# A change to a kernel

A Trainium2 kernel in Tile. Each change is traced through the code before it is run; then its result is given, and at the end why.

## The inputs

From the reference program:

~~~python
D_MODEL = 1024
BATCH = 1
SEQ = 4096
DEPTH = 1
CHUNK = 64
Q_BLOCK = 128
FOX_HEADS = 8
FOX_HEAD_DIM = 64
FOX_WIDTH = FOX_HEADS * FOX_HEAD_DIM
RET_HEADS = 4
RET_HEAD_DIM = 128
RET_WIDTH = RET_HEADS * RET_HEAD_DIM
D_MIX = FOX_WIDTH + RET_WIDTH
SPLIT_SIZES = [FOX_WIDTH, FOX_WIDTH, FOX_WIDTH, FOX_WIDTH, FOX_HEADS, RET_WIDTH, RET_WIDTH, RET_WIDTH, RET_WIDTH]
D_IN = sum(SPLIT_SIZES)
ROPE_BASE = 10000.0
NORM_EPS = 1e-6
GN_EPS = 1e-5
kernel_name = "hybrid_fox_retention_block"
_drawn_inputs = setup_inputs
def setup_inputs(seed: int = 0) -> dict:
    key = jax.random.key(seed)
    kx, kg1, kin, kfb, kout, kg2 = jax.random.split(key, 6)
    x = jax.random.normal(kx, (BATCH, SEQ, D_MODEL), jnp.float32)
    pre_norm_gain = 1.0 + 0.02 * jax.random.normal(kg1, (DEPTH, D_MODEL), jnp.float32)
    w_in = jax.random.normal(kin, (DEPTH, D_MODEL, D_IN), jnp.float32) * (D_MODEL ** -0.5)
    fox_forget_bias = jnp.linspace(1.0, 6.0, FOX_HEADS, dtype=jnp.float32)[None, :] + 0.01 * jax.random.normal(kfb, (DEPTH, FOX_HEADS), jnp.float32)
    w_out = jax.random.normal(kout, (DEPTH, D_MIX, D_MODEL), jnp.float32) * (D_MIX ** -0.5)
    post_norm_gain = 1.0 + 0.02 * jax.random.normal(kg2, (DEPTH, D_MODEL), jnp.float32)
    return {"x": x, "pre_norm_gain": pre_norm_gain, "w_in": w_in, "fox_forget_bias": fox_forget_bias, "w_out": w_out, "post_norm_gain": post_norm_gain}
def setup_inputs(seed=0):
    import zlib
    import numpy as np
    out = dict(_drawn_inputs(seed))
    spreads = {}
    factors = {}
    for name, (base, spread) in spreads.items():
        noise = np.random.default_rng([zlib.crc32(name.encode()), seed]).standard_normal(out[name].shape)
        drawn = base * np.exp(spread * noise) if base else spread * noise
        out[name] = __import__('jax').numpy.asarray(drawn.astype(out[name].dtype))
    for name, factor in factors.items():
        out[name] = (out[name] * factor).astype(out[name].dtype)
    return out
~~~

## The kernel

This version passes the check below. Parts that the changes do not touch are left out, as marked.

~~~python
import math
from contextlib import ExitStack
import concourse.bass as bass
import concourse.tile as tile
from concourse import mybir
from concourse._compat import with_exitstack
F32 = mybir.dt.float32
F32R = mybir.dt.float32r
F16 = mybir.dt.float16
BF16 = mybir.dt.bfloat16
AF = mybir.ActivationFunctionType
ALU = mybir.AluOpType
AX = mybir.AxisListType
D = 1024
KT = 8
FH = 8
RH = 4
NEG = -1.0e30
NORM_EPS = 1e-6
GN_EPS = 1e-5
# ... lines 21 to 26 stand in the diff
    tc: tile.TileContext,
    x: bass.AP,
    pre_gain: bass.AP,
    w_in: bass.AP,
    fbias: bass.AP,
    w_out: bass.AP,
    post_gain: bass.AP,
    rope: bass.AP,
    cst: bass.AP,
    chunk_decay,
    out: bass.AP,
):
    nc = tc.nc
    S = x.shape[1]
    NT = S // 128
    NB = S // 512
    x2 = x[0]
    w2 = w_in[0]
# ... lines 45 to 51 stand in the diff
    cnt = [0]
    def SB(tag, shape, dt=F32):
        cnt[0] += 1
        return sbp.tile(shape, dt, tag=tag, name=f"{tag}_{cnt[0]}", bufs=BUFS.get(tag, 1))
    def PS(tag):
        cnt[0] += 1
        return psp.tile([128, 512], F32, tag=tag, name=f"{tag}_{cnt[0]}", bufs=BUFS[tag])
    def DR(name, shape, dt=F32):
        return drp.tile(shape, dt, tag=name, name=name)
    def f32(ap):
        return ap.bitcast(F32)
    def mm(o, lhsT, rhs, start, stop):
# ... lines 64 to 82 stand in the diff
        nc.vector.tensor_scalar(out=o, in0=a, scalar1=s1, scalar2=s2, op0=op0, op1=op1)
    def stt(o, a, s, b, op0, op1):
        nc.vector.scalar_tensor_tensor(out=o, in0=a, scalar=s, in1=b, op0=op0, op1=op1)
    XT = DR("XT", [NB, KT, 128, 2, 512])
    QL = [DR(f"QL{h}", [2, 64, S]) for h in range(FH)]
    KL = [DR(f"KL{h}", [2, 64, S]) for h in range(FH)]
    CK = DR("CK", [3, FH, S])
    ZO = DR("ZO", [3, 512])
    VD = [DR(f"VD{g}", [4, 128, NT, 129], F16) for g in range(2)]
    ZD = [DR(f"ZD{g}", [4, 128, NT, 64]) for g in range(2)]
    MX = [DR(f"MX{b}", [KT, 128, 4, 128]) for b in range(NB)]
    NC1 = 256 + RH * 128 + 2 * RH
    csb = SB("csb", [128, NC1])
    tri = csb[:, 0:128]
    idf = csb[:, 128:256]
    dpt = csb[:, 256 : 256 + RH * 128].rearrange("p (h i) -> p h i", h=RH)
    kdec = csb[:, 256 + RH * 128 : 256 + RH * 128 + RH]
    epsp = csb[:, 256 + RH * 128 + RH : NC1]
    idb = SB("idb", [128, 128], BF16)
    maskT = SB("maskT", [128, 128], BF16)
    maskM = SB("maskM", [128, 128], BF16)
    gain = SB("gain", [128, KT])
    fbb = SB("fbb", [128, FH])
    wff = SB("wff", [128, KT, FH])
    nhalf = SB("nhalf", [128, 4])
    onesr = SB("onesr", [1, 128])
    vsc = [SB(f"vsc{g}", [128, 2]) for g in range(2)]
    state = [SB(f"state{h}", [128, 5, 128]) for h in range(2)]
    def setup():
        dma(gain, pre_gain[0].rearrange("(k p) -> p k", p=128))
        dma(csb, cst[:, 0:NC1])
    def setup2():
        dma(wff, w2[:, 2048 : 2048 + FH].rearrange("(k p) e -> p k e", p=128))
        dma(fbb, fbias[0:1, :].to_broadcast([128, FH]))
        nc.vector.memset(nhalf, -0.5)
        nc.vector.memset(onesr, 1.0)
        mk = SB("s2", [128, 2, 128])
        dma(mk, cst[:, NC1 : NC1 + 256].rearrange("p (a i) -> p a i", a=2))
        zo = SB("s2", [3, 512])
        nc.vector.memset(zo, 1.0)
        nc.vector.memset(zo[0:1], 0.0)
        dma(ZO, zo)
        on = SB("s2", [FH, 512])
        nc.vector.memset(on, 1.0)
        for b in range(NB):
            dma(CK[0, :, b * 512 : (b + 1) * 512], on)
        nc.vector.tensor_copy(out=idb, in_=idf)
# ... lines 130 to 136 stand in the diff
            dma(raw, src[:, :, (g % 2) * 256 : (g % 2) * 256 + 256])
        else:
            dma(raw, wo2[k * 128 : (k + 1) * 128, :].rearrange("p (s c) -> p s c", s=4))
        return raw
    def w_split(g, k, raw):
        wt = SB("w", [128, 2, 1024 + FH], F32R)
        r = raw.rearrange("p s c -> p (s c)")
        if g == 4:
            nc.scalar.copy(out=wt[:, 0, 0:1024], in_=r)
            tt(wt[:, 1, 0:1024], r, f32(wt[:, 0, 0:1024]), ALU.subtract)
            return wt
        if g == 0:
            parts = [(r[:, 0:768], 0, 768), (wff[:, k, :], 768, 776), (r[:, 768:1024], 776, 1032)]
        else:
            parts = [(r, 0, 1024)]
        gk = gain[:, k : k + 1]
        for src, a, b in parts:
            nc.scalar.activation(out=wt[:, 0, a:b], in_=src, func=AF.Copy, scale=gk)
            stt(wt[:, 1, a:b], src, gk, f32(wt[:, 0, a:b]), ALU.mult, ALU.subtract)
        return wt
    def v_scale(g, W):
        mk = SB("sm", [128, KT])
        for k in range(KT):
            nc.vector.tensor_reduce(out=mk[:, k : k + 1], in_=f32(W[k][:, 0, 512:768]), axis=AX.X, op=ALU.max, apply_absolute_value=True)
        m1 = SB("sm", [128, 1])
        nc.vector.tensor_reduce(out=m1, in_=mk, axis=AX.X, op=ALU.max)
        p = PS("gen")
        nc.tensor.transpose(p[0:1, 0:128], m1, idf)
        m2 = SB("sm", [1, 1])
        nc.vector.tensor_reduce(out=m2, in_=p[0:1, 0:128], axis=AX.X, op=ALU.max)
        ts(m2, m2, 1e-30, 1.0 / 32.0, ALU.max, ALU.mult)
        p2 = PS("gen")
        mm(p2[:, 0:1], onesr, m2, True, True)
        nc.vector.tensor_copy(out=vsc[g][:, 1:2], in_=p2[:, 0:1])
        nc.vector.reciprocal(out=vsc[g][:, 0:1], in_=vsc[g][:, 1:2])
        ts(vsc[g][:, 0:1], vsc[g][:, 0:1], 0.5, None, ALU.mult, ALU.bypass)
    def a_load(b, i):
        xs = []
        for t in (2 * i, 2 * i + 1):
            xt_ = SB("s4", [128, D])
# ... lines 177 to 201 stand in the diff
    def a_k(b, xs, i, k, X):
        if i == 0:
            X.append(SB("xt" if b % 2 == 0 else "kc", [128, 2, 512], F32R))
        o = X[k]
        p = PS("gen")
        for t in range(2):
# ... lines 208 to 216 stand in the diff
        return o
    def unit(outs, lhs, rhss):
        for k in range(KT):
            for i, (pw, px) in enumerate(PASSES):
                for o, r in zip(outs, rhss):
                    mm(o, lhs(k, pw, px), r(k, pw, px), k == 0 and i == 0, k == KT - 1 and i == 2)
            yield k
    def unit_T(W, X, col, p):
        return unit([p], lambda k, pw, px: W[k][:, pw, col : col + 128], [lambda k, pw, px: X[k][:, px, :]])
    def unit_N(W, X, t, cols, ps):
        return unit(
            ps,
            lambda k, pw, px: X[k][:, px, t * 128 : (t + 1) * 128],
# ... lines 230 to 271 stand in the diff
        e = SB("sm", [128, n])
# ... lines 273 to 295 stand in the diff
                nc.vector.tensor_copy(out=c[:, sl], in_=p[0:FH, sl])
# ... lines 297 to 307 stand in the diff
        raws = [w_raw(0, 0)]
# ... lines 309 to 363 stand in the diff
        def __init__(self, g):
            self.g = g
            self.W, self.X, self.raws = [], [], []
# ... lines 367 to 378 stand in the diff
    def group_blocks(G):
        X = G.X
        for b in range(NB):
            nX = []
            def hook(k, b=b, nX=nX):
                if b + 1 < NB:
                    nX.append(xt_load(b + 1, k))
                else:
                    nxt_group[G.g].pre(k)
            yield b, X, hook
            G.done = b + 1
            X = nX
    def fill_f1():
        G = f1
        G.finish_pre()
        W = G.W
        yield 10000.0
        v_scale(1, W)
        for b, X, hook in group_blocks(G):
            for j in range(4):
# ... lines 399 to 405 stand in the diff
                for k in unit_N(W, X, t, ((512, 1024),), [p]):
# ... lines 407 to 434 stand in the diff
            psc.rearrange("p (c i) -> p c i", c=4),
# ... lines 436 to 502 stand in the diff
                    p = PS("gen")
# ... lines 504 to 520 stand in the diff
    chunk_list = [(h, c) for h in range(FH) for c in range(NB)]
    need_f1 = [lambda n: None]
    def load_chunk(h, c):
        if h >= 4:
            need_f1[0](c + 1)
        kc = SB("kc", [128, 2, 512], F32R)
        sl = slice(c * 512, (c + 1) * 512)
        dma(f32(kc[:, 0, :]), KL[h].rearrange("w p t -> (w p) t")[:, sl])
        dma(f32(kc[0:3, 1, :]), CK[:, h, sl])
        dma(f32(kc[3:67, 1, :]), KL[h][0, :, sl])
        vt = SB("vt", [128, 4, 129], F16)
        dma(vt, VD[h // 4][h % 4, :, 4 * c : 4 * c + 4, :])
        chunks[h, c] = (kc, vt)
    xqs = {}
    lqs = {}
    def load_x(n):
        if n >= len(items):
            return
        h, qb = items[n]
        if h >= 4:
            need_f1[0](qb + 1)
        xq = SB("xq", [128, 512], F32R)
        sl = slice(qb * 512, (qb + 1) * 512)
        dma(f32(xq[0:3, :]), ZO)
        dma(f32(xq[3:67, :]), QL[h][1, :, sl])
        xqs[n] = xq
    def load_lq(n):
        if n >= len(items):
            return
# ... lines 550 to 556 stand in the diff
        if n >= len(items):
            return
        h, qb = items[n]
        xq = xqs[n]
        mrow = SB("mrow", [128, 4, NB])
        for t in range(4):
            for c in range(qb + 1):
                kc, _ = chunks[h, c]
                diag = c == qb
                w = 128 * (t + 1) if diag else 512
                wm = max(w, 256)
                p = PS("mx")
                mm(p[:, 0:wm], xq[0:67, t * 128 : (t + 1) * 128], kc[0:67, 1, 0:wm], True, not diag)
                if diag:
# ... lines 571 to 582 stand in the diff
            pass
    def attention():
        for i in range(min(len(chunk_list), BUFS["kc"])):
            load_chunk(*chunk_list[i])
        cpos = [BUFS["kc"]]
        for n in range(4):
            load_x(n)
        for n in range(2):
# ... lines 591 to 598 stand in the diff
            _, vt = chunks_use[it["n"], kt]
            if first:
                it["acc"] = [PS("pv"), PS("pv")]
            for t in range(max(0, i), 4):
                a = it["acc"][t // 2]
                o = (t % 2) * 256
                sl = slice(t * 128, (t + 1) * 128)
                v = vt[:, kt % 4, :]
                mm(a[:, o : o + 129], ph[:, sl], v, first and t % 2 == 0, False)
                mm(a[:, o : o + 65], pl[:, sl], v[:, 0:65], False, i == t)
            if qb == NB - 1 and kt % 4 == 3 and cpos[0] < len(chunk_list):
                load_chunk(*chunk_list[cpos[0]])
                cpos[0] += 1
            if i == 1 or last:
                b = 0 if i == 1 else 1
                if b == 0:
                    it["ac"] = SB("s2", [128, 4, 129])
                nc.scalar.copy(
                    out=it["ac"][:, 2 * b : 2 * b + 2, :],
# ... lines 618 to 636 stand in the diff
            xq = xqs.pop(n)
# ... lines 638 to 644 stand in the diff
                c, kk = kt // 4, kt % 4
                kc, vt = chunks[h, c]
                chunks_use[n, kt] = (kc, vt)
                i = kt - 4 * qb
                q0 = max(0, i) * 128
                qm = min(q0, 256)
                st = PS("st")
                mm(st[:, qm:512], kc[0:67, 1, kk * 128 : (kk + 1) * 128], xq[0:67, qm:512], True, False)
                mm(st[:, qm:512], kc[:, 0, kk * 128 : (kk + 1) * 128], lq[:, qm:512], False, i < 0)
                if i >= 0:
                    mm(st[:, q0 : q0 + 128], idb, maskT, False, True)
                pf = SB("pf", [128, 512])
                ph = SB("ph", [128, 512], F16)
# ... lines 658 to 664 stand in the diff
                    em += 1
                    next(mg, None)
                if len(pvq) > LAG:
                    emit_pv()
                yield 1000.0 * (512 - q0) / 512
            drain(mg)
            load_x(n + 4)
            load_lq(n + 2)
        while pvq:
            emit_pv()
    def fill_o():
        G = og
        G.finish_pre()
        W = G.W
        gb = SB("s4", [128, D])
        dma(gb, post_gain[0:1, :].to_broadcast([128, D]))
        yield 10000.0
        banks = [0]
        def bank():
            banks[0] += 1
            return PS("gen" if attn_alive[0] else ("gen", "st", "mx")[banks[0] % 3])
        def prep(n):
            b, t = n // 4, n % 4
            mxt = SB("s4", [128, KT, 128])
            dma(mxt, MX[b][:, :, t, :].rearrange("e p d -> p e d"))
            X = []
            yield 0
            for half in range(2):
                p = bank()
                for e in range(4):
                    nc.tensor.transpose(p[:, e * 128 : (e + 1) * 128], mxt[:, half * 4 + e, :], idf)
                o = SB("xt", [128, 2, 512], F32R)
                split_bank(p, o)
# ... lines 698 to 703 stand in the diff
            if n == 0 or (n not in preps):
                preps[n] = None
                while not all((h, b) in attn_done for h in range(FH)):
                    yield -1
# ... lines 708 to 716 stand in the diff
            for hf in range(2):
                p = bank()
                if n + 1 < NT and nxt is None and all((h, (n + 1) // 4) in attn_done for h in range(FH)):
                    flush()
                    preps[n + 1] = nxt = prep(n + 1)
                    next(nxt)
                for k in unit(
                    [p],
                    lambda k, pw, px: X[k][:, px, :],
                    [lambda k, pw, px: W[k][:, pw, hf * 512 : (hf + 1) * 512]],
                ):
# ... lines 728 to 743 stand in the diff
    def fillers():
        yield from fill_f1()
        yield from fill_r(r0)
        yield from fill_r(r1)
        yield from fill_o()
    with tc.manual_schedule():
        phase_f0()
        fg = fillers()
        alive = [True]
        def step_fill():
            try:
                tick()
                return next(fg)
            except StopIteration:
                alive[0] = False
                return -1
        def need(n):
            while f1.done < n and alive[0]:
                step_fill()
            flush()
        need_f1[0] = need
        RATIO = 1.18
        credit = 0.0
        for c in attention():
            tick()
            credit = min(credit + c * RATIO, 4000.0)
            while credit > 0 and alive[0]:
                u = step_fill()
                if u < 0:
                    break
                credit -= u
        attn_alive[0] = False
        flush()
        while alive[0]:
            if step_fill() < 0 and alive[0]:
                raise RuntimeError("the filler is blocked")
def _constants(S):
    import numpy as np
    half = 64
    f = np.float32
    inv = (f(1.0) / (f(10000.0) ** (np.arange(half, dtype=f) / f(half)))).astype(f)
    ang = (np.arange(S, dtype=f)[:, None] * inv[None, :]).astype(f)
    cos = np.cos(ang.astype(np.float64)).astype(f).T
    sin = np.sin(ang.astype(np.float64)).astype(f).T
    tab = np.stack([np.concatenate([cos, cos], 0), np.concatenate([-sin, sin], 0)], 0)
    rope = np.ascontiguousarray(tab.reshape(2, 128, S // 512, 512).transpose(2, 1, 0, 3))
    lg = np.log1p(-np.exp(np.linspace(math.log(1.0 / 32), math.log(1.0 / 512), RH)))
    dk = 128.0 ** -0.5
    i = np.arange(128)
    ii, jj = i[None, :], i[:, None]
    tri = (jj <= ii).astype(f)
    mT = np.where(jj > ii, f(NEG), f(0.0)).astype(f)
    parts = [tri, np.eye(128, dtype=f)]
    for h in range(RH):
        same = (ii // 64) == (jj // 64)
# ... lines 799 to 801 left out
        parts.append((d * np.exp(-lg[h] * (ii + 1.0)) * dk).astype(f))
    parts.append(np.stack([np.exp(lg[h] * (127.0 - i)) * dk for h in range(RH)], 1).astype(f))
    parts.append(np.stack([GN_EPS * np.exp(-2.0 * lg[h] * (i + 1.0)) for h in range(RH)], 1).astype(f))
    parts += [mT, np.ascontiguousarray(mT.T)]
    cst = np.ascontiguousarray(np.concatenate(parts, 1))
    return rope, cst, [float(np.exp(lg[h] * 128.0)) for h in range(RH)]
_INS = ["x", "pre_norm_gain", "w_in", "fox_forget_bias", "w_out", "post_norm_gain"]
def kernel(**inputs):
# ... lines 810 to 817 left out
    rope, cst, decay = _constants(shape[1])
    named = [(n, inputs[n]) for n in _INS] + [("rope", rope), ("cst", cst)]
    for name, a in named:
        a = _np.ascontiguousarray(a)
        arrays[f"in_{name}_dram"] = a
        args.append(nc.dram_tensor(f"in_{name}_dram", a.shape, _mybir.dt.from_np(a.dtype), kind="ExternalInput").ap())
# ... lines 824 to 828 left out
~~~

## The check

Each version is built for the chip and then run in the instruction-level simulator with its race detector on. The run must end, and the outputs must be finite and agree with the reference within bounds. A version can fail by a data race, a semaphore race, a deadlock, NaN or inf, wrong values, a read of memory that it has not written, or a refusal by the build. The simulator fills memory that was never written with NaN and refuses most reads of bytes that still belong to an earlier tile. Tile gives a tile its slot at its first write; tiles of one tag take their slots in the order in which the code first writes them, while other ready work may be reordered; a deadlock over slots is found when the kernel is built.

## Change 1, to the kernel above

~~~diff
--- before.py
+++ after.py
@@ -21,6 +21,7 @@
 PSHIFT = 24.0
 PASSES = ((0, 0), (0, 1), (1, 0))
 COST_MM = 216.0
+PLO_POOL = (1,)
 @with_exitstack
 def kernel_body(
     ctx: ExitStack,
@@ -45,7 +46,7 @@
     wo2 = w_out[0]
     out2 = out[0]
     KC = max(8, NB + 1)
-    BUFS = dict(w=8, xt=8, kc=KC, vt=KC, s4=7, xq=4, lq=2, s2=8, pf=2, ph=4, pl=4, sm=16, cc=2, st=2, mx=2, pv=2, gen=2)
+    BUFS = dict(w=8, xt=8, kc=KC, vt=KC, s4=5, xq=4, lq=2, s2=9, z1=5, pf=2, ph=5, pl=5, sm=13, cc=2, st=2, mx=2, pv=2, gen=2)
     sbp = ctx.enter_context(tc.tile_pool(name="sbp", bufs=1))
     psp = ctx.enter_context(tc.tile_pool(name="psp", bufs=1, space=bass.MemoryType.PSUM))
     drp = ctx.enter_context(tc.tile_pool(name="drp", bufs=1, space=bass.MemoryType.DRAM))
@@ -64,19 +65,17 @@
         nc.tensor.matmul(out=o, lhsT=lhsT, rhs=rhs, start=start, stop=stop, skip_group_check=True)
     def dma(o, i):
         nc.sync.dma_start(out=o, in_=i)
-    waiting = []
-    def later(o, i, n=4):
-        waiting.append([n, o, i])
+    chains = []
+    def spawn(gen):
+        if next(gen, None) is not None:
+            chains.append(gen)
     def tick():
-        for w in waiting:
-            w[0] -= 1
-        while waiting and waiting[0][0] <= 0:
-            _, o, i = waiting.pop(0)
-            dma(o, i)
+        for c in list(chains):
+            if next(c, None) is None:
+                chains.remove(c)
     def flush():
-        while waiting:
-            _, o, i = waiting.pop(0)
-            dma(o, i)
+        while chains:
+            tick()
     def tt(o, a, b, op):
         nc.vector.tensor_tensor(out=o, in0=a, in1=b, op=op)
     def ts(o, a, s1, s2, op0, op1):
@@ -130,7 +129,7 @@
         nc.vector.tensor_copy(out=maskT, in_=mk[:, 0, :])
         nc.vector.tensor_copy(out=maskM, in_=mk[:, 1, :])
     def w_raw(g, k):
-        raw = SB("s4", [128, 4, 256])
+        raw = SB("s4" if g else "kc", [128, 4, 256])
         if g < 4:
             base = 0 if g < 2 else 2048 + FH
             src = w2[k * 128 : (k + 1) * 128, base : base + 2048].rearrange("p (s c) -> p s c", s=4)
@@ -177,25 +176,29 @@
             dma(xt_, x2[b * 512 + t * 128 : b * 512 + (t + 1) * 128, :])
             xs.append(xt_)
         return xs
+    def ptt(o, a, b, op):
+        nc.gpsimd.tensor_tensor(out=o, in0=a, in1=b, op=op)
     def rstd_of(ss, n, scale, eps):
-        v = SB("sm", [128, 4])
-        ts(v[:, 0:n], ss[:, 0:n], scale, eps, ALU.mult, ALU.add)
-        r = SB("sm", [128, 4])
-        nc.gpsimd.tensor_tensor(out=r[:, 0:n], in0=v[:, 0:n], in1=nhalf[:, 0:n], op=ALU.pow)
-        a = SB("sm", [128, 4])
-        tt(a[:, 0:n], r[:, 0:n], r[:, 0:n], ALU.mult)
-        tt(a[:, 0:n], a[:, 0:n], v[:, 0:n], ALU.mult)
-        ts(a[:, 0:n], a[:, 0:n], -0.5, 1.5, ALU.mult, ALU.add)
-        tt(r[:, 0:n], r[:, 0:n], a[:, 0:n], ALU.mult)
+        v, r, a = (SB("sm", [128, 4])[:, 0:n] for _ in range(3))
+        nc.gpsimd.tensor_scalar(out=v, in0=ss[:, 0:n], scalar1=scale, scalar2=eps, op0=ALU.mult, op1=ALU.add)
+        ptt(r, v, nhalf[:, 0:n], ALU.pow)
+        ptt(a, r, r, ALU.mult)
+        ptt(a, a, v, ALU.mult)
+        nc.gpsimd.tensor_scalar(out=a, in0=a, scalar1=-0.5, scalar2=1.5, op0=ALU.mult, op1=ALU.add)
+        ptt(r, r, a, ALU.mult)
         return r
     def a_norm(xs):
         ss = SB("sm", [128, 4])
         for t in range(2):
             junk = SB("s2", [128, D], BF16)
             nc.scalar.activation(out=junk, in_=xs[t], func=AF.Square, accum_out=ss[:, t : t + 1])
+            yield 1
         r = rstd_of(ss, 2, 1.0 / D, NORM_EPS)
+        yield 1
+        yield 1
         for t in range(2):
             ts(xs[t], xs[t], r[:, t : t + 1], None, ALU.mult, ALU.bypass)
+            yield 1
     def split_bank(p, o):
         nc.scalar.copy(out=o[:, 0, :], in_=p)
         tt(o[:, 1, :], p, f32(o[:, 0, :]), ALU.subtract)
@@ -208,9 +211,12 @@
             nc.tensor.transpose(p[:, t * 128 : (t + 1) * 128], xs[t][:, k * 128 : (k + 1) * 128], idf)
         sl = slice(i * 256, i * 256 + 256)
         nc.scalar.copy(out=o[:, 0, sl], in_=p[:, 0:256])
+        yield 1
         tt(o[:, 1, sl], p[:, 0:256], f32(o[:, 0, sl]), ALU.subtract)
         if i == 1:
-            later(XT[b, k], f32(o))
+            for _ in range(3):
+                yield 1
+            dma(XT[b, k], f32(o))
     def xt_load(b, k):
         o = SB("xt", [128, 2, 512], F32R)
         dma(f32(o), XT[b, k])
@@ -230,42 +236,52 @@
             [lambda k, pw, px, c=c: W[k][:, pw, c[0] : c[1]] for c in cols],
         )
     def evac_qk(p, g, b, j):
+        ih = 1 if j < 2 else 0
         if g == 0:
             hi, lo = SB("xq", [128, 512], F32R), SB("lq", [128, 512], F32R)
         else:
             st = SB("s4", [128, 2, 512], F32R)
-            ih = 1 if j < 2 else 0
             hi, lo = st[:, ih, :], st[:, 1 - ih, :]
         nc.scalar.copy(out=hi, in_=p)
+        yield 1
         tt(lo, p, f32(hi), ALU.subtract)
+        for _ in range(3):
+            yield 1
         dst = QL if j < 2 else KL
         sl = slice(b * 512, (b + 1) * 512)
         for a in range(2):
             h = 4 * g + 2 * (j % 2) + a
             ps = slice(a * 64, (a + 1) * 64)
             if g == 0:
-                ih = 1 if j < 2 else 0
-                later(dst[h][ih, :, sl], f32(hi[ps]))
-                later(dst[h][1 - ih, :, sl], f32(lo[ps]))
+                dma(dst[h][ih, :, sl], f32(hi[ps]))
+                dma(dst[h][1 - ih, :, sl], f32(lo[ps]))
             else:
-                later(dst[h][:, :, sl].rearrange("w p t -> p w t"), f32(st[ps]))
+                dma(dst[h][:, :, sl].rearrange("w p t -> p w t"), f32(st[ps]))
     def fox_stage():
         vst = SB("s4", [128, 4, 4, 129], F16)
         nc.gpsimd.memset(vst[:, :, :, 64:65], 1.0)
-        zst = SB("s4", [128, 4, 4, 64])
-        return vst, zst
-    def evac_vz(pv_, pz, g, t, vst, zst):
+        return vst, [None]
+    def evac_vz(pv_, pz, g, b, t, vst, zst, pf_=None, ff=None):
+        if t % 2 == 0:
+            zst[0] = SB("s2", [128, 4, 2, 64])
+        zs = zst[0]
         f = vsc[g][:, 0:1]
         pvh = pv_.rearrange("p (h d) -> p h d", h=4)
         nc.scalar.activation(out=vst[:, :, t, 0:64], in_=pvh, func=AF.Copy, scale=f)
+        th = SB("z1", [128, 256])
+        nc.scalar.activation(out=th, in_=pz, func=AF.Tanh, scale=0.5)
+        if pf_ is not None:
+            tt(ff[:, t, :], pf_, fbb, ALU.add)
+        yield 1
         stt(vst[:, :, t, 65:129], pvh, f, vst[:, :, t, 0:64], ALU.mult, ALU.subtract)
-        th = SB("s2", [128, 256])
-        nc.scalar.activation(out=th, in_=pz, func=AF.Tanh, scale=0.5)
-        stt(zst[:, :, t, :], th.rearrange("p (h d) -> p h d", h=4), 1.0, pz.rearrange("p (h d) -> p h d", h=4), ALU.add, ALU.mult)
-    def store_vz(g, b, vst, zst):
-        later(VD[g][:, :, 4 * b : 4 * b + 4, :].rearrange("h p t d -> p h (t d)"), vst.rearrange("p h t d -> p h (t d)"))
-        later(ZD[g][:, :, 4 * b : 4 * b + 4, :].rearrange("h p t d -> p h (t d)"), zst.rearrange("p h t d -> p h (t d)"))
-    def forget_block(b, ff, carry):
+        stt(zs[:, :, t % 2, :], th.rearrange("p (h d) -> p h d", h=4), 1.0, pz.rearrange("p (h d) -> p h d", h=4), ALU.add, ALU.mult)
+        for _ in range(3):
+            yield 1
+        if t % 2:
+            dma(ZD[g][:, :, 4 * b + t - 1 : 4 * b + t + 1, :].rearrange("h p t d -> p h (t d)"), zs.rearrange("p h t d -> p h (t d)"))
+        if t == 3:
+            dma(VD[g][:, :, 4 * b : 4 * b + 4, :].rearrange("h p t d -> p h (t d)"), vst.rearrange("p h t d -> p h (t d)"))
+    def forget_block(b, ff):
         n = 4 * FH
         f = ff.rearrange("p t h -> p (t h)")
         a = SB("sm", [128, n])
@@ -273,23 +289,38 @@
         y = SB("sm", [128, n])
         q = SB("sm", [128, n])
         y2 = SB("sm", [128, n])
+        yield 1
+        yield 1
         stt(a, f, -1.0, f, ALU.mult, ALU.min)
+        yield 1
         nc.scalar.activation(out=e, in_=a, func=AF.Exp)
+        yield 1
         ts(y, e, 2.0, None, ALU.add, ALU.bypass)
+        yield 1
         nc.vector.reciprocal(out=y, in_=y)
+        yield 1
         tt(y, y, e, ALU.mult)
+        yield 1
         tt(y2, y, y, ALU.mult)
+        yield 1
         ts(q, y2, 1.0 / 17.0, None, ALU.mult, ALU.bypass)
         for c in (15.0, 13.0, 11.0, 9.0, 7.0, 5.0, 3.0):
+            yield 1
             stt(q, q, 1.0 / c, y2, ALU.add, ALU.mult)
+        yield 1
         stt(q, q, 1.0, y, ALU.add, ALU.mult)
         ts(a, f, 0.0, None, ALU.min, ALU.bypass)
+        yield 1
         lf = SB("sm", [128, 4, FH])
         stt(lf.rearrange("p t h -> p (t h)"), q, -2.0, a, ALU.mult, ALU.add)
+        yield 1
+        yield 1
         p = PS("gen")
         for t in range(4):
             mm(p[0:FH, t * 128 : (t + 1) * 128], lf[:, t, :], tri, t == 0, t == 3)
+        yield 1
         c = SB("s2", [FH, 512])
+        carry = carries[-1]
         for t in range(4):
             sl = slice(t * 128, (t + 1) * 128)
             if t == 0 and carry is None:
@@ -297,11 +328,17 @@
             else:
                 prev = carry[:, 511:512] if t == 0 else c[:, t * 128 - 1 : t * 128]
                 ts(c[:, sl], p[0:FH, sl], prev, None, ALU.add, ALU.bypass)
-        st = SB("s4", [FH, 2, 512], F32R)
-        nc.scalar.activation(out=st[:, 0, :], in_=c, func=AF.Copy, scale=-8.0)
-        stt(st[:, 1, :], c, -8.0, f32(st[:, 0, :]), ALU.mult, ALU.subtract)
-        later(CK[1:3, :, b * 512 : (b + 1) * 512].rearrange("r h t -> h r t"), f32(st))
-        return c
+            yield 1
+        carries.append(c)
+        hi, lo = SB("xq", [FH, 512], F32R), SB("lq", [FH, 512], F32R)
+        nc.scalar.activation(out=hi, in_=c, func=AF.Copy, scale=-8.0)
+        yield 1
+        stt(lo, c, -8.0, f32(hi), ALU.mult, ALU.subtract)
+        for _ in range(3):
+            yield 1
+        dma(CK[1, :, b * 512 : (b + 1) * 512], f32(hi))
+        dma(CK[2, :, b * 512 : (b + 1) * 512], f32(lo))
+    carries = [None]
     def phase_f0():
         setup()
         xa = a_load(0, 0)
@@ -309,55 +346,61 @@
         xb = a_load(0, 1)
         raws.append(w_raw(0, 1))
         setup2()
-        a_norm(xa)
+        spawn(a_norm(xa))
+        flush()
         W = []
         X = []
         for k in range(KT):
             W.append(w_split(0, k, raws[k]))
             if k + 2 < KT:
                 raws.append(w_raw(0, k + 2))
-            a_k(0, xa, 0, k, X)
-        a_norm(xb)
+            spawn(a_k(0, xa, 0, k, X))
+            tick()
+        spawn(a_norm(xb))
+        flush()
         for k in range(KT):
-            a_k(0, xb, 1, k, X)
+            spawn(a_k(0, xb, 1, k, X))
+            tick()
         v_scale(0, W)
-        carry = None
         for b in range(NB):
             more = b + 1 < NB
             nX = []
+            todo = []
             if more:
                 xa = a_load(b + 1, 0)
                 xb = a_load(b + 1, 1)
+                todo = [(xa, 0, k) for k in range(KT)] + [(xb, 1, k) for k in range(KT)]
             ff = SB("sm", [128, 4, FH])
+            ticks = [0]
+            def f0_tick(last_k=None):
+                ticks[0] += 1
+                n = ticks[0]
+                tick()
+                if more:
+                    if n == 9:
+                        spawn(a_norm(xa))
+                    if n == 18:
+                        spawn(a_norm(xb))
+                    if n >= 28 and n % 2 == 0 and todo:
+                        xs, i, k = todo.pop(0)
+                        spawn(a_k(b + 1, xs, i, k, nX))
             for j in range(4):
                 p = PS("st")
                 for k in unit_T(W, X, j * 128, p):
-                    tick()
-                evac_qk(p, 0, b, j)
-                if more:
-                    if j == 0:
-                        a_norm(xa)
-                    else:
-                        for k in ((0, 1, 2), (3, 4, 5), (6, 7))[j - 1]:
-                            a_k(b + 1, xa, 0, k, nX)
-                    if j == 2:
-                        a_norm(xb)
+                    f0_tick()
+                spawn(evac_qk(p, 0, b, j))
             vst, zst = fox_stage()
             for t in range(4):
-                if more:
-                    a_k(b + 1, xb, 1, 2 * t, nX)
-                    a_k(b + 1, xb, 1, 2 * t + 1, nX)
                 pa = PS("mx")
                 pb = PS("pv")
                 last = not more and t == 3
                 for k in unit_N(W, X, t, ((512, 776), (776, 1032)), [pa[:, 0:264], pb[:, 0:256]]):
-                    tick()
+                    f0_tick()
                     if last:
                         f1.pre(k)
-                evac_vz(pa[:, 0:256], pb[:, 0:256], 0, t, vst, zst)
-                tt(ff[:, t, :], pa[:, 256:264], fbb, ALU.add)
-            store_vz(0, b, vst, zst)
-            carry = forget_block(b, ff, carry)
+                spawn(evac_vz(pa[:, 0:256], pb[:, 0:256], 0, b, t, vst, zst, pa[:, 256:264], ff))
+            assert not todo
+            spawn(forget_block(b, ff))
             X = nX
         flush()
     class Group:
@@ -367,12 +410,12 @@
             self.done = 0
         def pre(self, k):
             self.raws.append(w_raw(self.g, k))
-            if k >= 2:
-                self.W.append(w_split(self.g, k - 2, self.raws[k - 2]))
+            if k >= 1:
+                self.W.append(w_split(self.g, k - 1, self.raws[k - 1]))
             if self.g < 4:
                 self.X.append(xt_load(0, k))
         def finish_pre(self):
-            for k in (KT - 2, KT - 1):
+            for k in (KT - 1,):
                 self.W.append(w_split(self.g, k, self.raws[k]))
     f1, r0, r1, og = Group(1), Group(2), Group(3), Group(4)
     nxt_group = {1: r0, 2: r1, 3: og}
@@ -399,7 +442,7 @@
                 p = PS("gen")
                 for k in unit_T(W, X, j * 128, p):
                     yield 3 * COST_MM
-                evac_qk(p, 1, b, j)
+                spawn(evac_qk(p, 1, b, j))
             vst, zst = fox_stage()
             for t in range(4):
                 p = PS("gen")
@@ -407,28 +450,55 @@
                     if t == 3:
                         hook(k)
                     yield 3 * COST_MM
-                evac_vz(p[:, 0:256], p[:, 256:512], 1, t, vst, zst)
-            store_vz(1, b, vst, zst)
-    def rope_evac(p, rp):
-        t1 = SB("s2", [128, 512])
+                spawn(evac_vz(p[:, 0:256], p[:, 256:512], 1, b, t, vst, zst))
+    def rope_evac(p, rp, o):
         t2 = SB("s2", [128, 512])
-        tt(t1, p, rp[:, 0, :], ALU.mult)
+        tt(o, p, rp[:, 0, :], ALU.mult)
+        yield 1
         tt(t2[0:64], p[64:128], rp[0:64, 1, :], ALU.mult)
+        yield 1
         tt(t2[64:128], p[0:64], rp[64:128, 1, :], ALU.mult)
-        tt(t1, t1, t2, ALU.add)
-        return t1
+        yield 1
+        tt(o, o, t2, ALU.add)
+    def group_norm(o, b, h, zz):
+        o3 = o.rearrange("p (c i) -> p c i", c=4)
+        mv = SB("sm", [128, 4, 2])
+        bs = SB("sm", [128, 4, 6])
+        yield 1
+        for c in range(4):
+            nc.vector.bn_stats(out=bs[:, c, :], in_=o3[:, c, :])
+            if c % 2:
+                yield 1
+        for c in range(4):
+            nc.vector.bn_aggr(out=mv[:, c, :], in_=bs[:, c, :])
+        yield 1
+        r = rstd_of(mv[:, :, 1], 4, 1.0, epsp[:, h : h + 1])
+        for _ in range(3):
+            yield 1
+        for c in range(4):
+            ts(o3[:, c, :], o3[:, c, :], mv[:, c, 0:1], r[:, c : c + 1], ALU.subtract, ALU.mult)
+            if c % 2:
+                yield 1
+        stt(o3, o3, 0.5, zz, ALU.mult, ALU.mult)
+        yield 1
+        yield 1
+        dma(MX[b][4 + h], o3)
     def retention(b, g, hh, qT, kT, vt, zt):
         h = 2 * (g - 2) + hh
         cd = chunk_decay[h]
+        cs = [slice(c * 128, (c + 1) * 128) for c in range(4)]
+        vh = slice(hh * 128, (hh + 1) * 128)
         pt = PS("gen")
         for c in range(4):
-            nc.tensor.transpose(pt[:, c * 128 : (c + 1) * 128], kT[:, c * 128 : (c + 1) * 128], idf)
+            nc.tensor.transpose(pt[:, cs[c]], kT[:, cs[c]], idf)
+        yield 4 * 109
         kd = SB("s2", [128, 512])
         nc.scalar.activation(out=kd, in_=pt, func=AF.Copy, scale=kdec[:, h : h + 1])
+        yield 0
         psc = PS("gen")
         for c in range(4):
-            sl = slice(c * 128, (c + 1) * 128)
-            mm(psc[:, sl], kT[:, sl], qT[:, sl], c == 0, c == 3)
+            mm(psc[:, cs[c]], kT[:, cs[c]], qT[:, cs[c]], c == 0, c == 3)
+        yield 4 * 218
         sT = SB("s2", [128, 512])
         tt(
             sT.rearrange("p (c i) -> p c i", c=4),
@@ -436,67 +506,59 @@
             dpt[:, h : h + 1, :].to_broadcast([128, 4, 128]),
             ALU.mult,
         )
-        yield 8 * 218
+        yield 0
         pu = PS("gen")
         for c in range(4):
-            mm(pu[:, c * 128 : (c + 1) * 128], kd[:, c * 128 : (c + 1) * 128], vt[:, c, hh * 128 : (hh + 1) * 128], c == 0, c == 3)
+            mm(pu[:, cs[c]], kd[:, cs[c]], vt[:, c, vh], c == 0, c == 3)
+        yield 4 * 218
         sa = state[hh]
         sl5 = [(4 * b + c) % 5 for c in range(5)]
         if b == 0:
             nc.vector.memset(sa[:, 0, :], 0.0)
         for c in range(4):
-            stt(sa[:, sl5[c + 1], :], sa[:, sl5[c], :], cd, pu[:, c * 128 : (c + 1) * 128], ALU.mult, ALU.add)
-        yield 4 * 218
+            stt(sa[:, sl5[c + 1], :], sa[:, sl5[c], :], cd, pu[:, cs[c]], ALU.mult, ALU.add)
+        yield 0
         po = PS("gen")
         for c in range(4):
-            sl = slice(c * 128, (c + 1) * 128)
-            mm(po[:, sl], sT[:, sl], vt[:, c, hh * 128 : (hh + 1) * 128], c == 0, False)
-            mm(po[:, sl], qT[:, sl], sa[:, sl5[c], :], False, c == 3)
-        mv = SB("sm", [128, 4, 2])
-        for c in range(4):
-            bs = SB("sm", [128, 6])
-            nc.vector.bn_stats(out=bs, in_=po[:, c * 128 : (c + 1) * 128])
-            nc.vector.bn_aggr(out=mv[:, c, :], in_=bs)
-        r = rstd_of(mv[:, :, 1], 4, 1.0, epsp[:, h : h + 1])
+            mm(po[:, cs[c]], sT[:, cs[c]], vt[:, c, vh], c == 0, False)
+            mm(po[:, cs[c]], qT[:, cs[c]], sa[:, sl5[c], :], False, c == 3)
+        yield 8 * 218
         o = SB("s2", [128, 512])
-        for c in range(4):
-            sl = slice(c * 128, (c + 1) * 128)
-            ts(o[:, sl], po[:, sl], mv[:, c, 0:1], r[:, c : c + 1], ALU.subtract, ALU.mult)
-        zz = zt[:, :, hh * 128 : (hh + 1) * 128]
-        stt(o.rearrange("p (c i) -> p c i", c=4), o.rearrange("p (c i) -> p c i", c=4), 0.5, zz, ALU.mult, ALU.mult)
-        later(MX[b][4 + h], o.rearrange("p (c i) -> p c i", c=4))
-        yield 8 * 218
+        nc.scalar.copy(out=o, in_=po)
+        spawn(group_norm(o, b, h, zt[:, :, vh]))
+        yield 0
+    def evac_r(p, t, vt, zt):
+        nc.scalar.copy(out=vt[:, t, :], in_=p[:, 0:256])
+        th = SB("z1", [128, 256])
+        nc.scalar.activation(out=th, in_=p[:, 256:512], func=AF.Tanh, scale=0.5)
+        yield 1
+        stt(zt[:, t, :], th, 1.0, p[:, 256:512], ALU.add, ALU.mult)
     def fill_r(G):
         g = G.g
         G.finish_pre()
         W = G.W
         yield 10000.0
-        pend = []
-        def pump():
-            if pend:
-                try:
-                    c = next(pend[0])
+        rets = []
+        def pump(k):
+            if k not in (3, 4, 6, 7):
+                return 0
+            while rets:
+                c = next(rets[0], None)
+                if c is not None:
                     return c
-                except StopIteration:
-                    pend.pop(0)
-                    return pump()
-            return None
+                rets.pop(0)
+            return 0
         for b, X, hook in group_blocks(G):
-            rp = SB("s4", [128, 2, 512])
-            dma(rp, rope[b])
             vt = SB("s4", [128, 4, 256])
             zt = SB("s4", [128, 4, 256])
             for t in range(4):
                 p = PS("gen")
                 for k in unit_N(W, X, t, ((512, 1024),), [p]):
-                    yield 3 * COST_MM
-                nc.scalar.copy(out=vt[:, t, :], in_=p[:, 0:256])
-                th = SB("s2", [128, 256])
-                nc.scalar.activation(out=th, in_=p[:, 256:512], func=AF.Tanh, scale=0.5)
-                stt(zt[:, t, :], th, 1.0, p[:, 256:512], ALU.add, ALU.mult)
-                c = pump()
-                if c:
-                    yield c
+                    yield 3 * COST_MM + pump(k)
+                spawn(evac_r(p, t, vt, zt))
+                if t == 2:
+                    rp = SB("s4", [128, 2, 512])
+                    dma(rp, rope[b])
             for hh in range(2):
                 qk = []
                 for j in (hh, 2 + hh):
@@ -504,17 +566,15 @@
                     for k in unit_T(W, X, j * 128, p):
                         if j == 3:
                             hook(k)
-                        yield 3 * COST_MM
-                    qk.append(rope_evac(p, rp))
-                    c = pump()
-                    if c:
-                        yield c
-                pend.append(retention(b, g, hh, qk[0], qk[1], vt, zt))
-        while True:
-            c = pump()
-            if not c:
-                break
-            yield c
+                        yield 3 * COST_MM + pump(k)
+                    o = SB("s2", [128, 512])
+                    spawn(rope_evac(p, rp, o))
+                    qk.append(o)
+                rets.append(retention(b, g, hh, qk[0], qk[1], vt, zt))
+        for _ in range(3):
+            yield 1000.0
+        while rets:
+            yield 1000.0 + pump(3)
     items = [(h, qb) for h in range(FH) for qb in range(NB)]
     attn_done = {}
     chunks = {}
@@ -550,7 +610,7 @@
         h, qb = items[n]
         lq = SB("lq", [128, 512], F32R)
         dma(f32(lq), QL[h].rearrange("w p t -> (w p) t")[:, qb * 512 : (qb + 1) * 512])
-        z = SB("s2", [128, 4, 64])
+        z = SB("z1", [128, 4, 64])
         dma(z, ZD[h // 4][h % 4, :, 4 * qb : 4 * qb + 4, :])
         lqs[n] = (lq, z)
     def max_tiles(n):
@@ -571,12 +631,15 @@
                     mm(p[:, w - 128 : w], idb, maskM, False, True)
                 nc.vector.tensor_reduce(out=mrow[:, t, c : c + 1], in_=p[:, 0:w], axis=AX.X, op=ALU.max)
                 yield 1
+        spawn(max_row(xq, mrow, qb))
+    def max_row(xq, mrow, qb):
         m4 = SB("sm", [128, 4])
         nc.vector.tensor_reduce(out=m4, in_=mrow[:, :, 0 : qb + 1], axis=AX.X, op=ALU.max, negate=True)
-        yield 0
+        yield 1
         p = PS("mx")
         for t in range(4):
             nc.tensor.transpose(p[0:1, t * 128 : (t + 1) * 128], m4[:, t : t + 1], idf)
+        yield 1
         ts(xq[0:1, :], p[0:1, :], PSHIFT, None, ALU.add, ALU.bypass)
     def drain(gen):
         for _ in gen:
@@ -591,8 +654,11 @@
             load_lq(n)
         drain(max_tiles(0))
         drain(max_tiles(1))
+        flush()
         pvq = []
-        LAG = 2
+        LAG = 3
+        def plo(kt):
+            return nc.gpsimd.tensor_tensor if PLO_POOL[kt % len(PLO_POOL)] else nc.vector.tensor_tensor
         def emit_pv():
             it, kt, i, ph, pl, first, last = pvq.pop(0)
             h, qb = items[it["n"]]
@@ -618,19 +684,24 @@
                     in_=it["acc"][b].rearrange("p (t d) -> p t d", t=2)[:, :, 0:129],
                 )
             if last:
-                finish_item(it)
+                spawn(finish_item(it))
         def finish_item(it):
             h, qb = items[it["n"]]
             ac = it["ac"]
             z = it["z"]
             rec = SB("sm", [128, 4, 1])
+            o = ac[:, :, 0:64]
+            yield 1
             nc.vector.reciprocal(out=rec, in_=ac[:, :, 64:65])
+            tt(o, o, ac[:, :, 65:129], ALU.add)
+            yield 1
             ts(rec, rec, vsc[h // 4][:, 1:2], None, ALU.mult, ALU.bypass)
-            o = ac[:, :, 0:64]
-            tt(o, o, ac[:, :, 65:129], ALU.add)
+            tt(o, o, z, ALU.mult)
+            yield 1
             tt(o, o, rec.to_broadcast([128, 4, 64]), ALU.mult)
-            tt(o, o, z, ALU.mult)
-            later(MX[qb][h // 2][:, :, (h % 2) * 64 : (h % 2) * 64 + 64], o)
+            for _ in range(3):
+                yield 1
+            dma(MX[qb][h // 2][:, :, (h % 2) * 64 : (h % 2) * 64 + 64], o)
             attn_done[h, qb] = True
         chunks_use = {}
         for n, (h, qb) in enumerate(items):
@@ -638,7 +709,7 @@
             lq, z = lqs.pop(n)
             it = dict(n=n, z=z)
             mg = max_tiles(n + 2)
-            nm = 4 * (items[n + 2][1] + 1) + 2 if n + 2 < len(items) else 0
+            nm = 4 * (items[n + 2][1] + 1) + 1 if n + 2 < len(items) else 0
             steps = 4 * (qb + 1)
             em = 0
             for kt in range(steps):
@@ -658,7 +729,7 @@
                 pl = SB("pl", [128, 512], F16)
                 nc.scalar.activation(out=pf[:, q0:512], in_=st[:, q0:512], func=AF.Exp, scale=0.125)
                 nc.scalar.activation(out=ph[:, q0:512], in_=st[:, q0:512], func=AF.Exp, scale=0.125)
-                tt(pl[:, q0:512], pf[:, q0:512], ph[:, q0:512], ALU.subtract)
+                plo(kt)(out=pl[:, q0:512], in0=pf[:, q0:512], in1=ph[:, q0:512], op=ALU.subtract)
                 pvq.append((it, kt, i, ph, pl, kt == 0, kt == steps - 1))
                 tgt = (nm * (kt + 1)) // steps
                 while em < tgt:
@@ -698,6 +769,20 @@
                 X += [o[:, :, e * 128 : (e + 1) * 128] for e in range(4)]
                 yield 440
             Xs[n] = X
+        def o_half(p, y, ss, hf, gb):
+            junk = SB("s2", [128, 512], BF16)
+            nc.scalar.activation(out=junk, in_=p, func=AF.Square, accum_out=ss[:, hf : hf + 1])
+            tt(y[:, hf * 512 : (hf + 1) * 512], p, gb[:, hf * 512 : (hf + 1) * 512], ALU.mult)
+            yield 1
+        def o_final(y, ss, xr, r0_):
+            yield 1
+            ptt(ss[:, 2:3], ss[:, 0:1], ss[:, 1:2], ALU.add)
+            r = rstd_of(ss[:, 2:3], 1, 1.0 / D, NORM_EPS)
+            for _ in range(3):
+                yield 1
+            stt(y, y, r[:, 0:1], xr, ALU.mult, ALU.add)
+            yield 1
+            dma(out2[r0_ : r0_ + 128, :], y)
         Xs = {}
         for n in range(NT):
             b, t = n // 4, n % 4
@@ -708,9 +793,10 @@
                 flush()
                 yield from prep(n)
             r0_ = n * 128
-            xr = SB("s4", [128, D])
+            tag = "s4" if attn_alive[0] else "kc"
+            xr = SB(tag, [128, D])
             dma(xr, x2[r0_ : r0_ + 128, :])
-            y = SB("s4", [128, D])
+            y = SB(tag, [128, D])
             ss = SB("sm", [128, 4])
             X = Xs.pop(n)
             nxt = None
@@ -728,16 +814,11 @@
                     yield 3 * COST_MM
                     if hf == 1 and nxt is not None and k in (1, 4):
                         yield next(nxt)
-                junk = SB("s2", [128, 512], BF16)
-                nc.scalar.activation(out=junk, in_=p, func=AF.Square, accum_out=ss[:, hf : hf + 1])
-                tt(y[:, hf * 512 : (hf + 1) * 512], p, gb[:, hf * 512 : (hf + 1) * 512], ALU.mult)
+                spawn(o_half(p, y, ss, hf, gb))
             if nxt is not None:
                 for c in nxt:
                     yield c
-            tt(ss[:, 2:3], ss[:, 0:1], ss[:, 1:2], ALU.add)
-            r = rstd_of(ss[:, 2:3], 1, 1.0 / D, NORM_EPS)
-            stt(y, y, r[:, 0:1], xr, ALU.mult, ALU.add)
-            later(out2[r0_ : r0_ + 128, :], y)
+            spawn(o_final(y, ss, xr, r0_))
         flush()
     preps = {}
     attn_alive = [True]
~~~

### Trace

1. Diff, in order.
- `PLO_POOL=(1,)`: the `pl` subtraction moves to GpSimd.
- `BUFS`: s4 7→5, s2 8→9, new z1=5, ph/pl 4→5, sm 16→13.
- `later`/`waiting` become generator chains (`spawn`, `tick`, `flush`).
- `w_raw` for g=0 uses tag kc.
- `rstd_of` runs on GpSimd.
- `a_norm`, `a_k`, `evac_qk`, `evac_vz`, `forget_block` yield between instructions. zst is halved into s2, th goes to z1, and the forget output goes to xq/lq.
- `phase_f0` has a tick schedule.
- `pre` splits k-1.
- `rope_evac`, `group_norm`, `retention`, `pump` are rearranged (tags s2, sm, gen).
- The attention z moves to z1, `max_row` is deferred, nm changes, LAG is 3, and `finish_item` is a chain.
- `fill_o` gets `o_half`/`o_final`, with xr and y in s4 or kc.

2. Does `spawn` drop work? It keeps a generator whose first `next` is not None, and every chain yields 1. `X.append` in `a_k` lies before its first yield, so X grows at once. `tick` iterates `list(chains)`, and no chain calls tick or spawn. Python order holds.

3. Space, bytes per partition: w 66048, xt 32768, kc 36864, vt 9288, s4 5×4128=20640, xq 8192, lq 4096, s2 9×2064=18576, z1 5120, pf 4096, ph 5120, pl 5120, sm 1664, mrow 128, csb 3104, idb and masks 768, gain/fbb/wff/nhalf 336, onesr 512, vsc 16, state 5120. Sum 227576, about 228000 with 32-byte rounding. The old sizes give 592 less (226984), already over 208 KiB, so the passing code was built against a larger bound; 224 KiB is 229376. It fits there by about 1.3 KB, and the exact bound is not printed.

4. Operands on GpSimd: `plo` reads pf and ph and writes pl, all SBUF. `rstd_of` reads ss, mv, nhalf, epsp, all SBUF. `o_final` adds ss columns. The Trainium skill's PSUM page bars GpSimd from PSUM; bn_stats now reads `o`, the SBUF copy of po, and no PSUM operand reaches GpSimd.

5. Phase f0 ticks: 4×8 + 4×8 = 64 per block. `a_norm(xa)` at n=9 ends near 16, and `a_norm(xb)` from 18 ends near 25. `todo` pops at 28, 30, ..., 58, which is 16 pops, so `assert not todo` holds, and the last `tt` comes at 59, before the next block reads nX.

6. `forget_block` spawns at the end of block b, after ff's fourth write. Counted in the next block: stt at tick 2, seven Horner steps at 9 to 15, lf at 17, p at 19, c at 20 to 23, append at 24. `carry = carries[-1]` is read at 20, after the earlier append. Does its gen bank meet the `a_k` banks? Those begin at 28 and live one tick each; p is finished at 23. Two banks suffice.

7. s4 in f0: four xs tiles at block start, and the old vst until tick 4, make 5 of 5. The new vst comes after tick 32, with the old one gone. Block 7 has no xs: vst plus two raws. In kc, eight g=0 raws precede X of block 1, and each raw's last read is its split. lq: one evac tile and one forget tile, 2 of 2. sm: forget's 7 at most, next to `a_norm`'s 4 (11 of 13).

8. `pre(k)` writes w for k-1 in the last unit, after the matmuls of iteration k. W[k-1] has had its last read there, so a slot is free. xt: X of block 7 is in kc, so `xt_load(0,k)` finds xt free.

9. Does retention read `kT` before `rope_evac` has written it? The spawn does the first `tt`, then the k=0 matmuls go out; ticks before k=1, 2, 3 do the remaining three. `pump` first acts at k=3, after the last add. At the group's end three yields give the same three ticks.

10. gen in fill_r: pumps at k=3,4,6,7 give pt, kd, psc, sT, then in the next unit pu, state, po, copy. Each auxiliary bank is read before the unit ends; the previous unit's p is last read at tick 2 (rope) or 1 (`evac_r`). At k=3 only the current p and pt live: two banks. The ninth pump pops a finished retention and starts the next one, still at k=3.

11. s4 in fill_r: old vt and zt, new vt and zt make 4. Group norm reads old zt at its tick 9, just before rp is loaded after t=2. In the last unit vt, zt, rp and two raws make 5 of 5. A third raw would block, but `w_split(k-1)` is emitted before raw k+1, so no cycle.

12. s2 with attention: q0, kd, sT, q1, t2 are 5; `ac` tiles add two or three. Nine hold. z1: at `load_lq(n+2)` z of n, n+1, n+2 live; the finish of n-1 is spawned at kt=2 of even a four-step item, and z is read by the second tick, before that load. With one th that is 4 of 5.

13. Chunks: during (h,7), nm=9. `tgt` is 1 at kt=3 (36//32) and 2 at kt=7 (72//32). The second step needs chunk (h+1,1), loaded in `emit_pv` of kt=3, which LAG 3 puts at kt=6. It exists one step ahead. `max_tiles` yields 4(qb+1) times and ends on the next call, so nm with +1 agrees.

14. `max_row` reads mrow at its spawn, so the one-slot mrow is free for the next item. Its mx bank is written one tick and read the next; `max_tiles` holds one more: two. xq row 0 is written within two ticks, an item before use; items 0 and 1 are covered by `flush()`. ph and pl: three queued plus the new one is 4 of 5.

15. MX: `attn_done` is set after the DMA of `finish_item`, and `prep` follows `flush()`, which also emits the group-norm stores. `fill_o` s4 while attention lives: gb, old xr and y, new xr, mxt is at most 5; the new y comes eight steps later, with the `o_final` chain done at its fifth tick. Afterwards kc serves. When attention ends, `flush()` sets every `attn_done`, so the "blocked" error has no path.

16. Weighing: no read precedes its writer in program order, and no tag needs more slots than it has. The riskiest new access is the second raw in the last unit of fill_r at 5 of 5 in s4, closed by the `w_split` of k-1 preceding the next `w_raw`. The one-step margin of chunk (h+1,1) closes by the `tgt` arithmetic. The residual risk is the tight space total and a missed slot count. The forecast is a pass.

Verdict before the run: it passes the check (chance of passing: 80 in 100).

### Result

The version passed the check.

## Why change 1 passed

A near version deadlocked:

~~~text
DeadlockException: Deadlock detected!
Tile s2_4612_21796 (needed by I-21824, InstTensorTensor from kernel.py::80) is waiting for a slot of tag 's2' of pool 'sbp' (bufs=8); all of that tag's slots are held by s2_4489_21332, s2_4506_21390, s2_4532_21485, s2_4578_21673, s2_4595_21740, s2_4602_21761, s2_4610_21793, s2_4611_21795.
Tile gen_4633_21872 (needed by I-21873, InstMatmult from kernel.py::65) is waiting for a slot of tag 'gen' of pool 'psp' (bufs=2); all of that tag's slots are held by gen_4556_21573, gen_4613_21798.
If the tiles on a line above must be live at the same time, raise bufs= for their tag or give some of them another tag.
[cut]
~~~

From that version to this one (the hunks that bear on the fault; 8 others are left out):

~~~diff
--- before.py
+++ after.py
@@ -47,5 +47,5 @@
     out2 = out[0]
     KC = max(8, NB + 1)
-    BUFS = dict(w=8, xt=8, kc=KC, vt=KC, s4=6, xq=4, lq=2, s2=8, pf=3, ph=5, pl=5, sm=16, cc=2, st=2, mx=2, pv=2, gen=2)
+    BUFS = dict(w=8, xt=8, kc=KC, vt=KC, s4=5, xq=4, lq=2, s2=9, z1=5, pf=2, ph=5, pl=5, sm=13, cc=2, st=2, mx=2, pv=2, gen=2)
     sbp = ctx.enter_context(tc.tile_pool(name="sbp", bufs=1))
     psp = ctx.enter_context(tc.tile_pool(name="psp", bufs=1, space=bass.MemoryType.PSUM))
@@ -526,5 +530,5 @@
     def evac_r(p, t, vt, zt):
         nc.scalar.copy(out=vt[:, t, :], in_=p[:, 0:256])
-        th = SB("s2", [128, 256])
+        th = SB("z1", [128, 256])
         nc.scalar.activation(out=th, in_=p[:, 256:512], func=AF.Tanh, scale=0.5)
         yield 1
@@ -606,5 +611,5 @@
         lq = SB("lq", [128, 512], F32R)
         dma(f32(lq), QL[h].rearrange("w p t -> (w p) t")[:, qb * 512 : (qb + 1) * 512])
-        z = SB("s2", [128, 4, 64])
+        z = SB("z1", [128, 4, 64])
         dma(z, ZD[h // 4][h % 4, :, 4 * qb : 4 * qb + 4, :])
         lqs[n] = (lq, z)
~~~

The place that bears on the fault is the pool tag s2 while `fill_r` runs beside attention. A `gen` bank from `unit_T` is freed only after `rope_evac` has read it, and two of those reads write `t2`, an s2 tile. If `t2` gets no slot, the bank stays held, the next unit's `p` takes the second of the two banks, the `PS("gen")` after that gets none, and the tensor queue stops.

Here `th` in `evac_r` and `z` in `load_lq` use `SB("z1", ...)`, with `z1=5`, and `s2=9`. The peak in s2 is q0, kd, sT, q1 and t2, plus two or three `ac` tiles: at most 8 of 9. z1 holds three z tiles plus a `th`: 4 of 5.

The near version has `s2=8` and keeps `th` and `z` in s2. Its message shows all eight slots held while `s2_4612`, needed by I-21824, a `tt`, waits for a slot. `gen_4633`, needed by a matmul, waits for a bank, with `gen_4556` and `gen_4613` held. The consecutive numbers `s2_4611`, `s2_4612`, `gen_4613` fit `o`, `t2` and the next unit's `p`, so the waiting tile is likely `t2`; the message does not name it. The z tiles free only through `finish_item`, behind blocked matmuls. The rule, that a tile waits for a slot of its tag, comes from the message.

On a chip. No chip run of this version is shown, and a pass in the simulator leaves that open.

The trace in hindsight. Step 12 decided it: its s2 count, with `th` and z moved to z1, is the one that fails in the near version, which has no z1. Step 8 is false in part: "X of block 7 is in kc" holds only for the handover out of `phase_f0`. In `fill_f1` and `fill_r`, `xt_load` puts every block in tag xt with 8 slots; `xt_load(0, k)` then relies on X[k] having had its last read in iteration k of the last unit. The conclusion stands. Recounted and right: 227576 bytes and the 592 difference, ticks 28 to 58, tick 9 of `group_norm`, 36//32 and 72//32. The result settles the doubt of step 3, that the exact space bound was not printed, and the residual slot doubt of step 16.

To carry over. When a change spreads evacuation over later ticks or moves tiles between tags, count the live tiles of every tag at the point where the two interleaved streams overlap. Check above all a scratch tile whose write must happen before a PSUM bank can be freed.
